# A change to a kernel

A Trainium2 kernel in Tile for eight cores. Each change is traced through the code before it is run; then its result is given, and at the end why.

## The inputs

From the reference program:

~~~python
D_MODEL = 2048
BATCH = 1
SEQ = 512
DEPTH = 1
CHUNK = 64
QBLOCK = 128
FOX_HEADS = 16
FOX_HEAD_DIM = 64
FOX_WIDTH = FOX_HEADS * FOX_HEAD_DIM
MLA_HEADS = 8
MLA_NOPE_DIM = 128
MLA_ROPE_DIM = 64
MLA_V_DIM = 128
MLA_Q_LORA = 512
MLA_KV_LORA = 256
MLA_QK_DIM = MLA_NOPE_DIM + MLA_ROPE_DIM
MLA_WIDTH = MLA_HEADS * MLA_V_DIM
ROPE_THETA = 10000.0
D_FF = 4 * D_MODEL
LN_EPS = 1e-5
RMS_EPS = 1e-6
N_ADA = 6
IN_SPLITS = (3 * FOX_WIDTH, FOX_HEADS, MLA_Q_LORA, MLA_KV_LORA, MLA_ROPE_DIM, D_MODEL, D_MODEL)
D_IN = sum(IN_SPLITS)
kernel_name = 'hybrid_fox_mla_sqrelu_block'
_drawn_inputs = setup_float32
def setup_float32(seed: int = 0) -> dict:
    key = jax.random.key(0)
    ks = jax.random.split(key, 24)
    beta = (8.0 * DEPTH) ** -0.25
    f32 = jnp.float32
    def nrm(k, shape, fan_in, mult=1.0):
        return jax.random.normal(k, shape, f32) * (fan_in ** -0.5) * mult
    def gain(k, shape):
        return 1.0 + 0.02 * jax.random.normal(k, shape, f32)
    def bias(k, shape):
        return 0.02 * jax.random.normal(k, shape, f32)
    return {
        'x': jax.random.normal(ks[0], (BATCH, SEQ, D_MODEL), f32),
        'c': jax.random.normal(ks[1], (BATCH, D_MODEL), f32),
        'w_ada': nrm(ks[2], (DEPTH, D_MODEL, N_ADA * D_MODEL), D_MODEL),
        'b_ada': bias(ks[3], (DEPTH, N_ADA * D_MODEL)),
        'w_in': nrm(ks[4], (DEPTH, D_MODEL, D_IN), D_MODEL),
        'b_forget': jax.random.uniform(ks[5], (DEPTH, FOX_HEADS), f32, minval=1.0, maxval=5.0),
        'g_q_norm': gain(ks[6], (DEPTH, MLA_Q_LORA)),
        'w_q_up': nrm(ks[7], (DEPTH, MLA_Q_LORA, MLA_HEADS * MLA_QK_DIM), MLA_Q_LORA),
        'g_kv_norm': gain(ks[8], (DEPTH, MLA_KV_LORA)),
        'w_kv_up': nrm(ks[9], (DEPTH, MLA_KV_LORA, MLA_HEADS * (MLA_NOPE_DIM + MLA_V_DIM)), MLA_KV_LORA),
        'w_branch_fox': nrm(ks[10], (DEPTH, FOX_WIDTH, D_MODEL), FOX_WIDTH),
        'w_branch_mla': nrm(ks[11], (DEPTH, MLA_WIDTH, D_MODEL), MLA_WIDTH),
        'w_out': nrm(ks[12], (DEPTH, D_MODEL, D_MODEL), D_MODEL, beta),
        'ln1_g': gain(ks[13], (DEPTH, D_MODEL)),
        'ln1_b': bias(ks[14], (DEPTH, D_MODEL)),
        'w_mlp_up': nrm(ks[15], (DEPTH, D_MODEL, D_FF), D_MODEL),
        'w_mlp_down': nrm(ks[16], (DEPTH, D_FF, D_MODEL), D_FF, beta),
        'ln2_g': gain(ks[17], (DEPTH, D_MODEL)),
        'ln2_b': bias(ks[18], (DEPTH, D_MODEL)),
    }
def setup_float32(seed=0):
    import zlib
    import numpy as np
    out = dict(_drawn_inputs(seed))
    spreads = {}
    factors = {'g_q_norm': 8.0,
     'w_q_up': 3.512,
     'g_kv_norm': 8.0,
     'ln1_g': 2.758,
     'ln1_b': 2.81,
     'ln2_g': 2.83,
     'ln2_b': 2.843}
    for name, (base, spread) in spreads.items():
        noise = np.random.default_rng([zlib.crc32(name.encode()), seed]).standard_normal(out[name].shape)
        drawn = base * np.exp(spread * noise) if base else spread * noise
        out[name] = __import__('jax').numpy.asarray(drawn.astype(out[name].dtype))
    for name, factor in factors.items():
        out[name] = (out[name] * factor).astype(out[name].dtype)
    return out
def setup_inputs():
    return {k: jnp.asarray(v).astype(jnp.bfloat16) for k, v in setup_float32(0).items()}
~~~

## The kernel

This version passes the check below. Parts that the changes do not touch are left out, as marked.

~~~python
import math
import numpy as np
import ml_dtypes
from concourse import bass, mybir
F32 = mybir.dt.float32
BF = mybir.dt.bfloat16
ACT = mybir.ActivationFunctionType
ALU = mybir.AluOpType
AX = mybir.AxisListType
GROUPS = [list(range(8))]
ALL = ("core_a", "core_b", "hbm")
P = 128
D = 2048
S = 512
ALPHA = 2.0 ** 0.25
LN_EPS = 1e-5
RMS_EPS = 1e-6
DEPTH = 3
CW = 106
# ... lines 20 to 34 left out
def _const_tables():
    bf = ml_dtypes.bfloat16
    ident = np.eye(P, dtype=np.float32)
# ... lines 38 to 45 left out
    mats = [ident, mask_f, mask_m]
# ... lines 47 to 62 left out
    tabs = np.stack([np.concatenate([cos, cos], 0), np.concatenate([sin, sin], 0), np.concatenate([cos, sin], 0)], 1)
# ... lines 64 to 66 left out
        np.eye(16, dtype=np.float32),
# ... lines 68 to 70 left out
def kernel(tc, ins, outs):
    nc = tc.nc
    mats_np, tabs_np, eye16_np, own_np, one_np = _const_tables()
    mats_d = nc.inline_tensor(mats_np, name="mats")
    tabs_d = nc.inline_tensor(tabs_np, name="tabs")
    eye_d = nc.inline_tensor(eye16_np, name="eye16")
    own_d = nc.inline_tensor(own_np, name="own")
    one_d = nc.inline_tensor(one_np, name="onevec")
    gcat = nc.dram_tensor("gcat", [8 * CW], BF)
    out = outs[0]
    with tc.sbuf_pool(name="main", bufs=1) as MP, tc.psum_pool(name="ps", bufs=1) as PS:
        def ring(shape, dtype, name):
            return MP.tile(shape, dtype, name=name, tag="w", bufs=24)
        def gbuf(name):
            return MP.tile([P, 8, 512], BF, name=name, tag="g8", bufs=4)
        def t(shape, dtype, name, bufs=1, tag=None):
            return MP.tile(shape, dtype, name=name, tag=tag or name, bufs=bufs)
        def f2(shape, dtype, name):
            return MP.tile(shape, dtype, name=name, tag="f2", bufs=10)
        def psA(shape, dtype=F32, name="psa"):
            return PS.tile(shape, dtype, name=name, tag="A", bufs=4)
        def psS(shape, dtype=F32, name="pss"):
            return PS.tile(shape, dtype, name=name, tag="S", bufs=2)
        def psT(shape, dtype=BF, name="pst"):
            return PS.tile(shape, dtype, name=name, tag="T", bufs=2)
        def exchange(dst, src, stream=None, **kw):
            with tc.collective(replica_groups=GROUPS, shared_outs=[dst], sems=1, stream=stream) as cc:
                (recv,) = cc.sems
                inc = cc.remote_dma_broadcast_einops(dst, src, remote_sem=recv, **kw)
                cc.wait_inc(recv, inc, acquire=[dst])
        mm = nc.tensor.matmul
# ... lines 102 to 113 stand in the diff
            if len(paced) >= DEPTH:
                tc.add_manual_dep(d.ins, paced[-DEPTH].ins.name,
# ... lines 116 to 121 stand in the diff
            xch.append(xt)
        def load_ada(v):
            tiles = []
            src = ins["w_ada"][0, :, bass.ds(pid * 256 + v * D, 256)].rearrange("(p k) c -> p k c", k=16)
            for h in range(2):
                a = ring([P, 8, 256], BF, f"ada{v}_{h}")
# ... lines 128 to 345 stand in the diff
        V.tensor_scalar(out=fy[:], in0=cgh[0:16, 0, :], scalar1=-1.0, scalar2=nbf[:], op0=ALU.mult, op1=ALU.add)
        fa = f2([16, S], F32, "fa")
        A.activation(fa[:], fy[:], ACT.Abs)
        A.activation(fa[:], fa[:], ACT.Exp, scale=-1.0)
        A.activation(fa[:], fa[:], ACT.Ln, bias=1.0)
        V.scalar_tensor_tensor(out=fa[:], in0=fy[:], scalar=0.0, in1=fa[:], op0=ALU.max, op1=ALU.add)
        fc = f2([16, S], F32, "fc")
        V.tensor_tensor_scan(out=fc[:], data0=ones_row[:], data1=fa[:], initial=0.0, op0=ALU.mult, op1=ALU.add)
# ... lines 354 to 358 left out
        V.tensor_tensor(out=fl[:], in0=fc[:], in1=fh[:], op=ALU.subtract)
# ... lines 360 to 365 left out
        V.tensor_reduce(out=rtot[:].rearrange("p a b -> p (a b)"), in_=rsg[:].rearrange("p r f -> p f r"), axis=AX.X, op=ALU.add)
        V.tensor_scalar(out=rtot[:, :, 0], in0=rtot[:, :, 0], scalar1=1.0 / (512 * MLA_SCALE ** 2),
                        scalar2=RMS_EPS / MLA_SCALE ** 2, op0=ALU.mult, op1=ALU.add)
        V.tensor_scalar(out=rtot[:, :, 1], in0=rtot[:, :, 1], scalar1=1.0 / 256, scalar2=RMS_EPS, op0=ALU.mult, op1=ALU.add)
# ... lines 370 to 382 stand in the diff
        rq, rkv = rbc
        tabq = f2([P, S], F32, "tabq")
        V.tensor_tensor(out=tabq[:], in0=rq[:], in1=tabs[:, 2, :], op=ALU.mult)
        def hilo(ps, scale_bc, name):
# ... lines 387 to 394 left out
        for i, src in enumerate((cgh, cgl)):
# ... lines 396 to 399 left out
        for i, src in enumerate((cgh, cgl)):
# ... lines 401 to 411 left out
        V.tensor_tensor(out=kr1[:], in0=pra[:], in1=tabs[:, 0, :], op=ALU.mult)
        V.tensor_tensor(out=kr2[:], in0=prb[:], in1=tabs[:, 1, :], op=ALU.mult)
        V.tensor_tensor(out=kr[:], in0=kr1[:], in1=kr2[:], op=ALU.add)
# ... lines 415 to 419 left out
        V.tensor_tensor(out=qr[:], in0=pqr[:], in1=tabq[:], op=ALU.mult)
# ... lines 421 to 427 left out
        ybuf = [t([P, 2, 256], BF, f"y{h}") for h in range(2)]
        def attend(kind, qi, half):
            w = (qi + 1) * P
            qs = slice(qi * P, qi * P + P)
            sp = psS([P, S], F32, "sp")
# ... lines 433 to 459 left out
            for kb in range(qi + 1):
                mm(yp[:], vv[:, kb, :], pT[:, kb, :], start=kb == 0, stop=kb == qi)
            o = slice((qi % 2) * P, (qi % 2) * P + P)
            if kind < 2:
                r = slice(64 * kind, 64 * kind + 64)
# ... lines 465 to 489 stand in the diff
                        mm(gp[:, j, :], wg[2 * s + dt // 8][:, dt % 8, j * P:(j + 1) * P], uT[dt // 4][:, dt % 4, hs],
                           start=dt == 0, stop=dt == 15)
                ge = f2([P, 2, 256], F32, "ge")
                A.activation(ge[:], gp[:], ACT.Exp, scale=-1.0)
                V.tensor_scalar(out=ge[:], in0=ge[:], scalar1=1e18, scalar2=None, op0=ALU.min)
                A.activation(ge[:], ge[:], ACT.Ln, bias=1.0)
                A.activation(tg[half][:, 2 * s:2 * s + 2, :], ge[:], ACT.Exp, scale=-1.0)
        mgb = []
        def branch(half):
            m = []
            for s in range(2):
                bp = psA([P, 2, 256], name="bp")
                for j in range(2):
                    for r in range(8):
                        mm(bp[:, j, :], wbr[s][:, r, j * P:(j + 1) * P], yg[half][:, r, s * 256:s * 256 + 256], start=r == 0, stop=r == 7)
                mt = t([P, 2, 256], BF, f"mt{s}", bufs=2)
                V.tensor_tensor(out=mt[:], in0=bp[:], in1=tg[half][:, 2 * s:2 * s + 2, :], op=ALU.mult)
                m.append(mt)
            ml = t([P, 2, 256], BF, "ml", bufs=2)
            V.tensor_tensor(out=ml[:], in0=m[0][:], in1=m[1][:], op=ALU.add)
# ... lines 510 to 519 stand in the diff
        s2p = t([P, 2], F32, "s2p")
        V.scalar_tensor_tensor(out=s2p[:], in0=mp2[:, 1, :], scalar=1.0, in1=vec[:, :, 4], op0=ALU.add, op1=ALU.add)
        gpr = t([P, 2], F32, "gpr")
        V.tensor_tensor(out=gpr[:], in0=vec[:, :, 6], in1=s2p[:], op=ALU.mult)
        bpr = t([P, 2], F32, "bpr")
# ... lines 525 to 530 stand in the diff
        def out_ln(half):
            hs = slice(half * 256, half * 256 + 256)
            op = psA([P, 2, 256], name="op")
            for j in range(2):
# ... lines 535 to 539 left out
            for j in range(2):
                V.scalar_tensor_tensor(out=z[:, j, :], in0=op[:, j, :], scalar=g1h[:, j:j + 1], in1=xaT[:, j, hs], op0=ALU.mult, op1=ALU.add)
            zq = t([P, 2, 256], BF, "zq", tag=("knl", "qnl")[half])
            V.tensor_tensor(out=zq[:], in0=z[:], in1=z[:], op=ALU.mult)
            sp = psS([P, 4], F32, "stp")
# ... lines 545 to 551 stand in the diff
            exchange(sg[:], st[:], stream="st", repeat="R p f -> S p R f")
            tot = t([P, 4], F32, "tot", bufs=2)
            V.tensor_reduce(out=tot[:], in_=sg[:].rearrange("p r f -> p f r"), axis=AX.X, op=ALU.add)
            V.tensor_scalar(out=tot[:], in0=tot[:], scalar1=1.0 / D, scalar2=None, op0=ALU.mult)
            m2 = t([P, 2], F32, "m2", bufs=2)
            V.tensor_tensor(out=m2[:], in0=tot[:, 0:2], in1=tot[:, 0:2], op=ALU.mult)
            V.tensor_tensor(out=m2[:], in0=tot[:, 2:4], in1=m2[:], op=ALU.subtract)
            sc4 = t([P, 4], F32, f"sc4{half}")
            A.activation(m2[:], m2[:], ACT.Ln, bias=epsc[:])
# ... lines 561 to 571 stand in the diff
            V.tensor_tensor(out=t1[:], in0=z[:], in1=rb, op=ALU.mult)
            V.tensor_tensor(out=t1[:], in0=t1[:], in1=nb, op=ALU.add)
            u2 = t([P, 2, 256], BF, "u2", tag=f"qa{half}")
            for j in range(2):
                A.activation(u2[:, j, :], t1[:, j, :], ACT.Identity, bias=bpr[:, j:j + 1], scale=gpr[:, j:j + 1])
# ... lines 577 to 584 stand in the diff
                hp = psA([P, 256], name="hp")
                for k in range(16):
                    mm(hp[:], w1[k // 2][:, k % 2, ht * P:(ht + 1) * P], ug[half][:, k // 2, (k % 2) * 256:(k % 2) * 256 + 256],
                       start=k == 0, stop=k == 15)
                rl = t([P, 256], BF, "rl", bufs=3)
                A.activation(rl[:], hp[:], ACT.Relu)
                V.tensor_tensor(out=hT[half][:, ht, :], in0=rl[:], in1=rl[:], op=ALU.mult)
        up(0)
        scw = ring([P, 16, P], BF, "scw")
        GP.tensor_copy(scw[:], scb[:, :, 0].unsqueeze(2).broadcast_to([P, 16, P]))
        g2p = psS([P, 256], F32, "g2p")
        for k in range(16):
            mm(g2p[:], scw[:, k, :], ada[5][k // 8][:, k % 8, :], start=k == 0, stop=k == 15)
        g2 = t([P, 256], F32, "g2")
        V.tensor_tensor(out=g2[:], in0=g2p[:], in1=bc4[:, 4, :], op=ALU.add)
        ga = f2([P, 2, 256], F32, "ga")
        V.tensor_scalar(out=ga[:], in0=bc4[:, 0:2, :], scalar1=ALPHA, scalar2=None, op0=ALU.mult)
        x1 = ring([P, 4, 256], F32, "x1")
        for b in range(4):
            zt = psT([P, 2, P], BF, "zt")
            for j in range(2):
                nc.tensor.transpose(out=zt[:, j, :], in_=zz[b // 2][:, j, (b % 2) * P:(b % 2) * P + P], identity=ident)
            s4 = rstd1[b // 2]
            V.tensor_scalar(out=x1[:, b, :], in0=zt[:].rearrange("p a b -> p (a b)"), scalar1=s4[:, b % 2:b % 2 + 1],
                            scalar2=s4[:, 2 + b % 2:3 + b % 2], op0=ALU.mult, op1=ALU.add)
            V.tensor_tensor(out=x1[:, b, :], in0=x1[:, b, :], in1=ga[:, 0, :], op=ALU.mult)
            V.tensor_tensor(out=x1[:, b, :], in0=x1[:, b, :], in1=ga[:, 1, :], op=ALU.add)
        up(1)
        def down(b):
            half = b // 2
            ts = slice((b % 2) * P, (b % 2) * P + P)
            part = ring([P, 8, 256], BF, f"part{b}")
            for ch in range(4):
                dp = psA([P, 512], name="dp")
                for ht in range(8):
                    mm(dp[:], hT[half][:, ht, ts], w2[ht][:, ch * 512:(ch + 1) * 512], start=ht == 0, stop=ht == 7)
                dst = part[:, 2 * ch:2 * ch + 2, :].rearrange("p a b -> p (a b)")
                if ch % 2 == 0:
                    A.copy(dst, dp[:])
                else:
                    V.tensor_copy(dst, dp[:])
            rv = ring([P, 8, 256], BF, f"rv{b}")
            exchange(rv[:], part[:], stream=f"d{b % 2}", rearrange="R p S f -> S p R f")
            a1 = f2([P, 4, 256], BF, "a1")
            V.tensor_tensor(out=a1[:], in0=rv[:, 0:4, :], in1=rv[:, 4:8, :], op=ALU.add)
            a2 = t([P, 2, 256], BF, "a2", tag=("kr", "qr")[b % 2])
            V.tensor_tensor(out=a2[:], in0=a1[:, 0:2, :], in1=a1[:, 2:4, :], op=ALU.add)
            a3 = t([P, 256], F32, "a3", tag=("vf", "vm")[b % 2])
            V.tensor_tensor(out=a3[:], in0=a2[:, 0, :], in1=a2[:, 1, :], op=ALU.add)
            V.tensor_tensor(out=a3[:], in0=a3[:], in1=g2[:], op=ALU.mult)
            st = t([P, 2], F32, "st2", bufs=2)
# ... lines 636 to 648 left out
            A.activation(m2[:], m2[:], ACT.Ln, bias=epsc[:])
            A.activation(rs[:], m2[:], ACT.Exp, scale=-0.5)
            V.tensor_scalar(out=r[:], in0=r[:], scalar1=tot[:, 0:1], scalar2=rs[:], op0=ALU.subtract, op1=ALU.mult)
            V.tensor_tensor(out=r[:], in0=r[:], in1=bc4[:, 2, :], op=ALU.mult)
            ob = t([P, 256], BF, "ob", bufs=2)
            V.tensor_tensor(out=ob[:], in0=r[:], in1=bc4[:, 3, :], op=ALU.add)
            og = ring([P, 8, 256], BF, f"og{b}")
            exchange(og[:], ob[:], stream=f"d{b % 2}", repeat="R p f -> S p R f")
            nc.sync.dma_start(out=out[0, b * P:(b + 1) * P, :], in_=og[:].rearrange("p r f -> p (r f)"))
        for b in range(4):
            down(b)
~~~

## The check

Each version is built for the chip and then run in the instruction-level simulator with its race detector on. The run must end, and the outputs must be finite and agree with the reference within bounds. A version can fail by a data race, a semaphore race, a deadlock, NaN or inf, wrong values, a read of memory that it has not written, or a refusal by the build. The simulator fills memory that was never written with NaN and refuses most reads of bytes that still belong to an earlier tile. Tile gives a tile its slot at its first write; tiles of one tag take their slots in the order in which the code first writes them, while other ready work may be reordered; a deadlock over slots is found when the kernel is built.

## Change 1, to the kernel above

~~~diff
--- before.py
+++ after.py
@@ -102,12 +102,9 @@
         V = nc.vector
         A = nc.scalar
         GP = nc.gpsimd
+        EN = mybir.EngineType
         A.preload_act_table_set("natural_log_exp_and_others")
         pid = nc.sync.partition_id()
-        cT = t([P, 16], BF, "cT")
-        A.dma_start(out=cT[:], in_=ins["c"][0, :].rearrange("(p k) -> p k", p=P))
-        xv = ins["x"][0].rearrange("(b p) d -> p b d", p=P)
-        xch = []
         paced = []
         def wload(dst, src, eng=None):
             d = (eng or nc.sync).dma_start(out=dst, in_=src)
@@ -116,6 +113,8 @@
                                   mybir.DependencyInfo(mybir.DependencyClass.Sync, mybir.DependencyReason.DATA), reason="paced load")
             paced.append(d)
             return d
+        xv = ins["x"][0].rearrange("(b p) d -> p b d", p=P)
+        xch = []
         def load_x(j, eng=None):
             xt = ring([P, 4, 512], BF, f"x{j}")
             wload(xt[:], xv[:, :, j * 512:(j + 1) * 512], eng)
@@ -128,218 +127,237 @@
                 wload(a[:], src[:, 8 * h:8 * h + 8, :])
                 tiles.append(a)
             return tiles
-        def load_win(col, width, name, maker=ring, per=P):
-            wt = maker([P, 16, width], BF, name)
-            src = ins["w_in"][0, :, bass.ds(col, width)].rearrange("(k p) c -> p k c", p=P)
-            wload(wt[:], src)
+        def load_win(col, width, name):
+            wt = ring([P, 16, width], BF, name)
+            wload(wt[:], ins["w_in"][0, :, bass.ds(col, width)].rearrange("(k p) c -> p k c", p=P))
             return wt
-        mats = t([P, 5, P], BF, "mats_sb")
-        A.dma_start(out=mats[:], in_=mats_d[:])
-        ident = mats[:, 0, :]
-        load_x(0, A)
         ada = {}
-        ada[1] = load_ada(1)
-        ada[0] = load_ada(0)
-        rows = t([8, 256], BF, "rows")
-        nc.sync.dma_start(out=rows[0:6, :], in_=ins["b_ada"][0].rearrange("(v d) -> v d", v=6)[:, bass.ds(pid * 256, 256)])
-        wc = load_win(pid * CW + 3072, CW, "wc")
-        load_x(1)
-        load_x(2)
-        load_x(3)
-        wk = load_win(pid * P + 1024, P, "wk")
-        wq = load_win(pid * P, P, "wq")
-        wv = load_win(pid * P + 2048, P, "wv")
-        A.dma_start(out=rows[6:7, :], in_=ins["ln1_g"][:, :])
-        A.dma_start(out=rows[7:8, :], in_=ins["ln1_b"][:, :])
-        GP.dma_start(out=gcat[0:16], in_=one_d[0:16])
-        GP.dma_start(out=gcat[784:848], in_=one_d[784:848])
-        GP.dma_start(out=gcat[16:528], in_=ins["g_q_norm"][0, :])
-        GP.dma_start(out=gcat[528:784], in_=ins["g_kv_norm"][0, :])
-        gown = t([CW, 1], BF, "gown")
-        nc.sync.dma_start(out=gown[:], in_=gcat[bass.ds(pid * CW, CW)].unsqueeze(1))
-        own = t([CW, 1, 2], BF, "own")
-        nc.sync.dma_start(out=own[:], in_=own_d[:, bass.ds(pid, 1), :])
-        bfor = t([16, 1], BF, "bfor")
-        nc.sync.dma_start(out=bfor[:], in_=ins["b_forget"][0, :].unsqueeze(1))
-        onehot = t([P, 2], F32, "onehot")
-        nc.sync.dma_start(out=onehot[64:80, :], in_=eye_d[:, bass.ds(pid * 2, 2)])
-        nc.sync.dma_start(out=onehot[96:112, :], in_=eye_d[:, bass.ds(pid * 2, 2)])
-        ones_bf = t([P, 1], BF, "ones_bf")
-        V.memset(ones_bf[:], 1.0)
-        epsc = t([P, 1], F32, "epsc")
-        V.memset(epsc[:], LN_EPS)
-        ones_f = t([P, P], F32, "ones_f")
-        V.memset(ones_f[:], 1.0)
-        ones_row = f2([16, S], F32, "ones_row")
-        V.memset(ones_row[:], 1.0)
-        th = t([P, 16], F32, "th")
-        A.activation(th[:], cT[:], ACT.Exp, scale=-1.0)
-        sc = t([P, 16], F32, "sc")
-        V.tensor_scalar(out=sc[:], in0=th[:], scalar1=1e30, scalar2=1.0, op0=ALU.min, op1=ALU.add)
-        V.reciprocal(sc[:], sc[:])
-        V.tensor_tensor(out=sc[:], in0=sc[:], in1=cT[:], op=ALU.mult)
-        scb = t([P, 16, 2], BF, "scb")
-        V.tensor_copy(scb[:, :, 0], sc[:])
-        V.tensor_tensor(out=scb[:, :, 1], in0=sc[:], in1=scb[:, :, 0], op=ALU.subtract)
-        vps = psT([P, 2, 8], BF, "vps")
-        for j in range(2):
-            nc.tensor.transpose(out=vps[:, j, :], in_=rows[:, j * P:(j + 1) * P], identity=mats[0:8, 0, 0:8])
-        vec = t([P, 2, 8], F32, "vec")
-        V.tensor_copy(vec[:], vps[:])
-        def mod_cols(vs, name):
-            ps = psS([P, len(vs), 2, 2], F32, name + "p")
-            for i, v in enumerate(vs):
-                for j in range(2):
-                    for k in range(16):
-                        mm(ps[:, i, j, :], ada[v][k // 8][:, k % 8, j * P:(j + 1) * P], scb[:, k, :], start=k == 0, stop=k == 15)
-            sums = t([P, len(vs), 2], F32, name)
-            V.tensor_reduce(out=sums[:], in_=ps[:], axis=AX.X, op=ALU.add)
-            return sums
-        mps = mod_cols((1, 0), "mod0")
-        ms = t([P, 4], F32, "ms")
-        V.scalar_tensor_tensor(out=ms[:, 0:2], in0=mps[:, 0, :], scalar=1.0, in1=vec[:, :, 1], op0=ALU.add, op1=ALU.add)
-        V.tensor_tensor(out=ms[:, 2:4], in0=mps[:, 1, :], in1=vec[:, :, 0], op=ALU.add)
-        mg = t([P, 8, 4], F32, "mg")
-        exchange(mg[:], ms[:], repeat="R p f -> S p R f")
-        xT = []
-        for j in range(4):
-            xt = ring([P, 4, S], BF, f"xT{j}")
-            xT.append(xt)
-            for i in range(4):
-                xp = psT([P, S], BF, "xp")
-                for b in range(4):
-                    nc.tensor.transpose(out=xp[:, b * P:(b + 1) * P], in_=xch[j][:, b, i * P:(i + 1) * P], identity=ident)
-                if i % 2 == 0:
-                    V.tensor_copy(xt[:, i, :], xp[:])
-                else:
-                    A.copy(xt[:, i, :], xp[:])
-        shl = t([P, 8, 2, 2], BF, "shl")
-        V.tensor_copy(shl[:, :, :, 0], mg[:, :, 2:4])
-        V.tensor_tensor(out=shl[:, :, :, 1], in0=mg[:, :, 2:4], in1=shl[:, :, :, 0], op=ALU.subtract)
-        whi = ring([P, 16, CW], BF, "whi")
-        wlo = ring([P, 16, CW], BF, "wlo")
-        uT = []
-        pc = psA([P, S], name="pc")
-        pk = psA([P, S], name="pk")
-        pq = psA([P, S], name="pq")
-        for j in range(4):
-            ds4 = slice(4 * j, 4 * j + 4)
-            wf = f2([P, 2, 2, CW], F32, "wf")
-            V.tensor_tensor(out=wf[:], in0=wc[:, ds4, :].rearrange("p (a b) c -> p a b c", a=2),
-                            in1=mg[:, 2 * j:2 * j + 2, 0:2].unsqueeze(3).broadcast_to([P, 2, 2, CW]), op=ALU.mult)
-            wf3 = wf[:].rearrange("p a b c -> p (a b) c")
-            A.copy(whi[:, ds4, :], wf3)
-            V.tensor_tensor(out=wlo[:, ds4, :], in0=wf3, in1=whi[:, ds4, :], op=ALU.subtract)
-            for i in range(4):
-                dt = 4 * j + i
-                mm(pc[0:CW, :], whi[:, dt, :], xT[j][:, i, :], start=dt == 0, stop=False)
-                mm(pc[0:CW, :], wlo[:, dt, :], xT[j][:, i, :], start=False, stop=dt == 15)
-        cbp = psS([P, 2], F32, "cbp")
-        for dt in range(16):
-            mm(cbp[0:CW, :], wc[:, dt, :], shl[:, dt // 2, dt % 2, :], start=dt == 0, stop=dt == 15)
-        cb = t([CW, 1], F32, "cb")
-        V.tensor_reduce(out=cb[:], in_=cbp[0:CW, :], axis=AX.X, op=ALU.add)
-        gof = t([CW, 1], F32, "gof")
-        V.tensor_copy(gof[:], gown[:])
-        cv = f2([CW, S], F32, "cv")
-        V.tensor_scalar(out=cv[:], in0=pc[0:CW, :], scalar1=cb[:], scalar2=gof[:], op0=ALU.add, op1=ALU.mult)
-        csq = f2([CW, S], BF, "csq")
-        A.activation(csq[:], pc[0:CW, :], ACT.Square, bias=cb[:])
-        chi = t([CW, S], BF, "cs")
-        A.copy(chi[:], cv[:])
-        clo = t([CW, S], BF, "rkv")
-        V.tensor_tensor(out=clo[:], in0=cv[:], in1=chi[:], op=ALU.subtract)
-        cgh = gbuf("cgh")
-        cgl = gbuf("cgl")
-        exchange(cgh[0:CW], chi[:], stream="h0", repeat="R p f -> S p R f")
-        exchange(cgl[0:CW], clo[:], stream="h1", repeat="R p f -> S p R f")
-        rsp = psS([P, 4, 2], F32, "rsp")
-        for b in range(4):
-            mm(rsp[:, b, :], csq[:, b * P:(b + 1) * P], own[:, 0, :], start=True, stop=True)
-        rss = t([P, 8], F32, "rss")
-        V.tensor_copy(rss[:], rsp[:].rearrange("p a b -> p (a b)"))
-        rsg = t([P, 8, 8], F32, "rsg")
-        exchange(rsg[:], rss[:], stream="st", repeat="R p f -> S p R f")
-        for j in range(4):
-            ut = ring([P, 4, S], BF, f"uT{j}")
-            uT.append(ut)
-            for i in range(4):
-                dt = 4 * j + i
-                s1 = mg[:, dt // 2, dt % 2:dt % 2 + 1]
-                s2 = mg[:, dt // 2, 2 + dt % 2:3 + dt % 2]
-                if i < 3:
-                    V.tensor_scalar(out=ut[:, i, :], in0=xT[j][:, i, :], scalar1=s1, scalar2=s2, op0=ALU.mult, op1=ALU.add)
-                else:
-                    A.activation(ut[:, i, :], xT[j][:, i, :], ACT.Identity, bias=s2, scale=s1)
-            for w, p in ((wk, pk), (wq, pq)):
+        with tc.manual_schedule(engines={EN.SP, EN.PE, EN.DVE, EN.Activation}):
+            cT = t([P, 16], BF, "cT")
+            A.dma_start(out=cT[:], in_=ins["c"][0, :].rearrange("(p k) -> p k", p=P))
+            mats = t([P, 5, P], BF, "mats_sb")
+            A.dma_start(out=mats[:], in_=mats_d[:])
+            ident = mats[:, 0, :]
+            load_x(0, A)
+            rows = t([8, 256], BF, "rows")
+            A.dma_start(out=rows[6:7, :], in_=ins["ln1_g"][:, :])
+            A.dma_start(out=rows[7:8, :], in_=ins["ln1_b"][:, :])
+            bfor = t([16, 1], BF, "bfor")
+            A.dma_start(out=bfor[:], in_=ins["b_forget"][0, :].unsqueeze(1))
+            GP.dma_start(out=gcat[0:16], in_=one_d[0:16])
+            GP.dma_start(out=gcat[784:848], in_=one_d[784:848])
+            GP.dma_start(out=gcat[16:528], in_=ins["g_q_norm"][0, :])
+            GP.dma_start(out=gcat[528:784], in_=ins["g_kv_norm"][0, :])
+            ada[1] = load_ada(1)
+            nc.sync.dma_start(out=rows[0:6, :], in_=ins["b_ada"][0].rearrange("(v d) -> v d", v=6)[:, bass.ds(pid * 256, 256)])
+            own = t([CW, 1, 2], BF, "own")
+            nc.sync.dma_start(out=own[:], in_=own_d[:, bass.ds(pid, 1), :])
+            ada[0] = load_ada(0)
+            gown = t([CW, 1], BF, "gown")
+            nc.sync.dma_start(out=gown[:], in_=gcat[bass.ds(pid * CW, CW)].unsqueeze(1))
+            onehot = t([P, 2], F32, "onehot")
+            nc.sync.dma_start(out=onehot[64:80, :], in_=eye_d[:, bass.ds(pid * 2, 2)])
+            nc.sync.dma_start(out=onehot[96:112, :], in_=eye_d[:, bass.ds(pid * 2, 2)])
+            wc = load_win(pid * CW + 3072, CW, "wc")
+            load_x(1)
+            load_x(2)
+            load_x(3)
+            wk = load_win(pid * P + 1024, P, "wk")
+            wq = load_win(pid * P, P, "wq")
+            wv = load_win(pid * P + 2048, P, "wv")
+            ones_bf = t([P, P], BF, "ones_bf")
+            V.memset(ones_bf[:], 1.0)
+            epsc = t([P, 1], F32, "epsc")
+            V.memset(epsc[:], LN_EPS)
+            ones_row = f2([16, S], F32, "ones_row")
+            V.memset(ones_row[:], 1.0)
+            qa = [t([112, S], BF, f"qa{h}") for h in range(2)]
+            ka = [t([112, S], BF, f"ka{h}") for h in range(2)]
+            for h in range(2):
+                GP.memset(qa[h][64:96, :], 0.0)
+                GP.memset(ka[h][64:96, :], 0.0)
+            th = t([P, 16], F32, "th")
+            A.activation(th[:], cT[:], ACT.Exp, scale=-1.0)
+            sc = t([P, 16], F32, "sc")
+            V.tensor_scalar(out=sc[:], in0=th[:], scalar1=1e30, scalar2=1.0, op0=ALU.min, op1=ALU.add)
+            V.reciprocal(sc[:], sc[:])
+            V.tensor_tensor(out=sc[:], in0=sc[:], in1=cT[:], op=ALU.mult)
+            scb = t([P, 16, 2], BF, "scb")
+            V.tensor_copy(scb[:, :, 0], sc[:])
+            V.tensor_tensor(out=scb[:, :, 1], in0=sc[:], in1=scb[:, :, 0], op=ALU.subtract)
+            xT = [ring([P, 4, S], BF, f"xT{j}") for j in range(4)]
+            def transpose_x(j):
+                for i in range(4):
+                    xp = psT([P, S], BF, "xp")
+                    for b in range(4):
+                        nc.tensor.transpose(out=xp[:, b * P:(b + 1) * P], in_=xch[j][:, b, i * P:(i + 1) * P], identity=ident)
+                    if i % 2 == 0:
+                        V.tensor_copy(xT[j][:, i, :], xp[:])
+                    else:
+                        A.copy(xT[j][:, i, :], xp[:])
+            transpose_x(0)
+            def mod_cols(vs, name):
+                ps = psS([P, len(vs), 2, 2], F32, name + "p")
+                for i, v in enumerate(vs):
+                    for j in range(2):
+                        for k in range(16):
+                            mm(ps[:, i, j, :], ada[v][k // 8][:, k % 8, j * P:(j + 1) * P], scb[:, k, :], start=k == 0, stop=k == 15)
+                sums = t([P, len(vs), 2], F32, name)
+                V.tensor_reduce(out=sums[:], in_=ps[:], axis=AX.X, op=ALU.add)
+                return sums
+            vps = psT([P, 2, 8], BF, "vps")
+            for j in range(2):
+                nc.tensor.transpose(out=vps[:, j, :], in_=rows[:, j * P:(j + 1) * P], identity=mats[0:8, 0, 0:8])
+            vec = t([P, 2, 8], F32, "vec")
+            V.tensor_copy(vec[:], vps[:])
+            mps = mod_cols((1, 0), "mod0")
+            ms = t([P, 4], F32, "ms")
+            V.scalar_tensor_tensor(out=ms[:, 0:2], in0=mps[:, 0, :], scalar=1.0, in1=vec[:, :, 1], op0=ALU.add, op1=ALU.add)
+            V.tensor_tensor(out=ms[:, 2:4], in0=mps[:, 1, :], in1=vec[:, :, 0], op=ALU.add)
+            mg = t([P, 8, 4], F32, "mg")
+            exchange(mg[:], ms[:], repeat="R p f -> S p R f")
+            gof = t([CW, 1], F32, "gof")
+            V.tensor_copy(gof[:], gown[:])
+            whi = ring([P, 16, CW], BF, "whi")
+            wlo = ring([P, 16, CW], BF, "wlo")
+            pc = psA([P, S], name="pc")
+            pk = psA([P, S], name="pk")
+            pq = psA([P, S], name="pq")
+            def split_w(j):
+                ds4 = slice(4 * j, 4 * j + 4)
+                wf = f2([P, 2, 2, CW], F32, "wf")
+                V.tensor_tensor(out=wf[:], in0=wc[:, ds4, :].rearrange("p (a b) c -> p a b c", a=2),
+                                in1=mg[:, 2 * j:2 * j + 2, 0:2].unsqueeze(3).broadcast_to([P, 2, 2, CW]), op=ALU.mult)
+                wf3 = wf[:].rearrange("p a b c -> p (a b) c")
+                A.copy(whi[:, ds4, :], wf3)
+                V.tensor_tensor(out=wlo[:, ds4, :], in0=wf3, in1=whi[:, ds4, :], op=ALU.subtract)
+            def c_part(j):
                 for i in range(4):
                     dt = 4 * j + i
-                    mm(p[:], w[:, dt, :], ut[:, i, :], start=dt == 0, stop=dt == 15)
-        qa = [t([112, S], BF, f"qa{h}") for h in range(2)]
-        ka = [t([112, S], BF, f"ka{h}") for h in range(2)]
-        for h in range(2):
-            GP.memset(qa[h][64:96, :], 0.0)
-            GP.memset(ka[h][64:96, :], 0.0)
-            for base in (64, 96):
-                GP.tensor_copy(qa[h][base:base + 16, :], onehot[base:base + 16, h:h + 1].broadcast_to([16, S]))
-        for h in range(2):
-            A.activation(qa[h][0:64, :], pq[64 * h:64 * h + 64, :], ACT.Copy, scale=0.125)
-            V.tensor_copy(ka[h][0:64, :], pk[64 * h:64 * h + 64, :])
-        pv = psA([P, 4, P], name="pv")
-        for b in range(4):
+                    mm(pc[0:CW, :], whi[:, dt, :], xT[j][:, i, :], start=dt == 0, stop=False)
+                    mm(pc[0:CW, :], wlo[:, dt, :], xT[j][:, i, :], start=False, stop=dt == 15)
+            transpose_x(1)
+            split_w(0)
+            c_part(0)
+            shl = t([P, 8, 2, 2], BF, "shl")
+            V.tensor_copy(shl[:, :, :, 0], mg[:, :, 2:4])
+            V.tensor_tensor(out=shl[:, :, :, 1], in0=mg[:, :, 2:4], in1=shl[:, :, :, 0], op=ALU.subtract)
+            split_w(1)
+            transpose_x(2)
+            c_part(1)
+            cbp = psS([P, 2], F32, "cbp")
             for dt in range(16):
-                mm(pv[:, b, :], uT[dt // 4][:, dt % 4, b * P:(b + 1) * P], wv[:, dt, :], start=dt == 0, stop=dt == 15)
-        vf = t([P, 4, P], BF, "vf")
-        V.tensor_copy(vf[:], pv[:])
-        wg = []
-        for s in range(2):
-            src = ins["w_in"][0, :, bass.ds(pid * 256 + 3920 + s * D, 256)].rearrange("(k p) c -> p k c", p=P)
+                mm(cbp[0:CW, :], wc[:, dt, :], shl[:, dt // 2, dt % 2, :], start=dt == 0, stop=dt == 15)
+            cb = t([CW, 1], F32, "cb")
+            V.tensor_reduce(out=cb[:], in_=cbp[0:CW, :], axis=AX.X, op=ALU.add)
+            split_w(2)
+            transpose_x(3)
+            c_part(2)
+            split_w(3)
+            c_part(3)
+            uT = [ring([P, 4, S], BF, f"uT{j}") for j in range(4)]
+            def make_u(j):
+                for i in range(4):
+                    dt = 4 * j + i
+                    s1 = mg[:, dt // 2, dt % 2:dt % 2 + 1]
+                    s2 = mg[:, dt // 2, 2 + dt % 2:3 + dt % 2]
+                    if i < 3:
+                        V.tensor_scalar(out=uT[j][:, i, :], in0=xT[j][:, i, :], scalar1=s1, scalar2=s2, op0=ALU.mult, op1=ALU.add)
+                    else:
+                        A.activation(uT[j][:, i, :], xT[j][:, i, :], ACT.Identity, bias=s2, scale=s1)
+            def kq_part(j):
+                for w, p in ((wk, pk), (wq, pq)):
+                    for i in range(4):
+                        dt = 4 * j + i
+                        mm(p[:], w[:, dt, :], uT[j][:, i, :], start=dt == 0, stop=dt == 15)
+            make_u(0)
+            make_u(1)
+            kq_part(0)
+            cv = f2([CW, S], F32, "cv")
+            V.tensor_scalar(out=cv[:], in0=pc[0:CW, :], scalar1=cb[:], scalar2=gof[:], op0=ALU.add, op1=ALU.mult)
+            csq = f2([CW, S], BF, "csq")
+            A.activation(csq[:], pc[0:CW, :], ACT.Square, bias=cb[:])
+            chi = t([CW, S], BF, "cs")
+            A.copy(chi[:], cv[:])
+            clo = t([CW, S], BF, "rkv")
+            V.tensor_tensor(out=clo[:], in0=cv[:], in1=chi[:], op=ALU.subtract)
+            cgh = gbuf("cgh")
+            cgl = gbuf("cgl")
+            exchange(cgh[0:CW], chi[:], stream="h0", repeat="R p f -> S p R f")
+            rsp = psS([P, 4, 2], F32, "rsp")
+            for b in range(4):
+                mm(rsp[:, b, :], csq[:, b * P:(b + 1) * P], own[:, 0, :], start=True, stop=True)
+            rss = t([P, 8], F32, "rss")
+            V.tensor_copy(rss[:], rsp[:].rearrange("p a b -> p (a b)"))
+            rsg = t([P, 8, 8], F32, "rsg")
+            exchange(rsg[:], rss[:], stream="st", repeat="R p f -> S p R f")
+            exchange(cgl[0:CW], clo[:], stream="h1", repeat="R p f -> S p R f")
+            make_u(2)
+            kq_part(1)
+            make_u(3)
+            kq_part(2)
+            kq_part(3)
             for h in range(2):
-                w = ring([P, 8, 256], BF, f"wg{s}_{h}")
-                wload(w[:], src[:, 8 * h:8 * h + 8, :])
-                wg.append(w)
-        wqu = t([P, 5, 256], BF, "wqu")
-        GP.memset(wqu[:, 0, :], 0.0)
-        nc.sync.dma_start(out=wqu[16:CW, 0, 0:192], in_=ins["w_q_up"][0, 0:90, :])
-        nc.sync.dma_start(out=wqu[0:CW, 1:4, 0:192], in_=ins["w_q_up"][0, 90:408, :].rearrange("(r p) c -> p r c", p=CW))
-        nc.sync.dma_start(out=wqu[0:104, 4, 0:192], in_=ins["w_q_up"][0, 408:512, :])
-        wkv = t([P, 4, 256], BF, "wkv")
-        GP.memset(wkv[:, 0, :], 0.0)
-        GP.memset(wkv[:, 3, :], 0.0)
-        nc.sync.dma_start(out=wkv[104:CW, 0, :], in_=ins["w_kv_up"][0, 0:2, :])
-        nc.sync.dma_start(out=wkv[0:CW, 1:3, :], in_=ins["w_kv_up"][0, 2:214, :].rearrange("(r p) c -> p r c", p=CW))
-        nc.sync.dma_start(out=wkv[0:42, 3, :], in_=ins["w_kv_up"][0, 214:256, :])
-        tabs = t([P, 3, S], BF, "tabs_sb")
-        nc.sync.dma_start(out=tabs[:], in_=tabs_d[:])
-        xs = f2([P, 4, 256], BF, "xs")
-        nc.sync.dma_start(out=xs[:], in_=xv[:, :, bass.ds(pid * 256, 256)])
-        wbr = []
-        for nme in ("w_branch_fox", "w_branch_mla"):
-            w = ring([P, 8, 256], BF, nme)
-            wload(w[:], ins[nme][0].rearrange("(k p) c -> p k c", p=P))
-            wbr.append(w)
-        wo = []
-        for h in range(2):
-            w = ring([P, 8, 256], BF, f"wo{h}")
-            wload(w[:], ins["w_out"][0, h * 1024:(h + 1) * 1024, :].rearrange("(k p) c -> p k c", p=P))
-            wo.append(w)
-        for v in (2, 4, 3):
-            ada[v] = load_ada(v)
-        w1 = []
-        for h in range(8):
-            w = ring([P, 2, 1024], BF, f"w1_{h}")
-            wload(w[:], ins["w_mlp_up"][0, h * 256:(h + 1) * 256, :].rearrange("(k p) c -> p k c", p=P))
-            w1.append(w)
-        ada[5] = load_ada(5)
-        bc4 = t([P, 5, 256], BF, "bc4")
-        for i, nme in enumerate(("ln1_g", "ln1_b", "ln2_g", "ln2_b")):
-            nc.sync.dma_start(out=bc4[:, i, :], in_=ins[nme][0, :].partition_broadcast(P))
-        nc.sync.dma_start(out=bc4[:, 4, :], in_=ins["b_ada"][0, bass.ds(pid * 256 + 5 * D, 256)].partition_broadcast(P))
-        w2 = []
-        for h in range(8):
-            w = ring([P, D], BF, f"w2_{h}")
-            wload(w[:], ins["w_mlp_down"][0, h * P:(h + 1) * P, :])
-            w2.append(w)
+                for base in (64, 96):
+                    GP.tensor_copy(qa[h][base:base + 16, :], onehot[base:base + 16, h:h + 1].broadcast_to([16, S]))
+            for h in range(2):
+                A.activation(qa[h][0:64, :], pq[64 * h:64 * h + 64, :], ACT.Copy, scale=0.125)
+                V.tensor_copy(ka[h][0:64, :], pk[64 * h:64 * h + 64, :])
+            pv = psA([P, 4, P], name="pv")
+            for b in range(4):
+                for dt in range(16):
+                    mm(pv[:, b, :], uT[dt // 4][:, dt % 4, b * P:(b + 1) * P], wv[:, dt, :], start=dt == 0, stop=dt == 15)
+            vf = t([P, 4, P], BF, "vf")
+            V.tensor_copy(vf[:], pv[:])
+            wqu = t([P, 5, 256], BF, "wqu")
+            GP.memset(wqu[:, 0, :], 0.0)
+            nc.sync.dma_start(out=wqu[16:CW, 0, 0:192], in_=ins["w_q_up"][0, 0:90, :])
+            nc.sync.dma_start(out=wqu[0:CW, 1:4, 0:192], in_=ins["w_q_up"][0, 90:408, :].rearrange("(r p) c -> p r c", p=CW))
+            nc.sync.dma_start(out=wqu[0:104, 4, 0:192], in_=ins["w_q_up"][0, 408:512, :])
+            wkv = t([P, 4, 256], BF, "wkv")
+            GP.memset(wkv[:, 0, :], 0.0)
+            GP.memset(wkv[:, 3, :], 0.0)
+            nc.sync.dma_start(out=wkv[104:CW, 0, :], in_=ins["w_kv_up"][0, 0:2, :])
+            nc.sync.dma_start(out=wkv[0:CW, 1:3, :], in_=ins["w_kv_up"][0, 2:214, :].rearrange("(r p) c -> p r c", p=CW))
+            nc.sync.dma_start(out=wkv[0:42, 3, :], in_=ins["w_kv_up"][0, 214:256, :])
+            tabs = t([P, 3, S], BF, "tabs_sb")
+            nc.sync.dma_start(out=tabs[:], in_=tabs_d[:])
+            xs = f2([P, 4, 256], BF, "xs")
+            nc.sync.dma_start(out=xs[:], in_=xv[:, :, bass.ds(pid * 256, 256)])
+            wg = []
+            for s in range(2):
+                src = ins["w_in"][0, :, bass.ds(pid * 256 + 3920 + s * D, 256)].rearrange("(k p) c -> p k c", p=P)
+                for h in range(2):
+                    w = ring([P, 8, 256], BF, f"wg{s}_{h}")
+                    wload(w[:], src[:, 8 * h:8 * h + 8, :])
+                    wg.append(w)
+            bc4 = t([P, 5, 256], BF, "bc4")
+            for i, nme in enumerate(("ln1_g", "ln1_b", "ln2_g", "ln2_b")):
+                nc.sync.dma_start(out=bc4[:, i, :], in_=ins[nme][0, :].partition_broadcast(P))
+            nc.sync.dma_start(out=bc4[:, 4, :], in_=ins["b_ada"][0, bass.ds(pid * 256 + 5 * D, 256)].partition_broadcast(P))
+            wbr = []
+            for nme in ("w_branch_fox", "w_branch_mla"):
+                w = ring([P, 8, 256], BF, nme)
+                wload(w[:], ins[nme][0].rearrange("(k p) c -> p k c", p=P))
+                wbr.append(w)
+            wo = []
+            for h in range(2):
+                w = ring([P, 8, 256], BF, f"wo{h}")
+                wload(w[:], ins["w_out"][0, h * 1024:(h + 1) * 1024, :].rearrange("(k p) c -> p k c", p=P))
+                wo.append(w)
+            for v in (2, 4, 3):
+                ada[v] = load_ada(v)
+            w1 = []
+            for h in range(8):
+                w = ring([P, 2, 1024], BF, f"w1_{h}")
+                wload(w[:], ins["w_mlp_up"][0, h * 256:(h + 1) * 256, :].rearrange("(k p) c -> p k c", p=P))
+                w1.append(w)
+            ada[5] = load_ada(5)
+            w2 = []
+            for h in range(8):
+                w = ring([P, D], BF, f"w2_{h}")
+                wload(w[:], ins["w_mlp_down"][0, h * P:(h + 1) * P, :])
+                w2.append(w)
         nbf = t([16, 1], F32, "nbf")
         V.tensor_scalar(out=nbf[:], in0=bfor[:], scalar1=-1.0, scalar2=None, op0=ALU.mult)
         fy = f2([16, S], F32, "fy")
@@ -370,13 +388,17 @@
         rroot = t([P, 4, 2], F32, "rroot")
         A.activation(rroot[:], rtot[:], ACT.Ln)
         A.activation(rroot[:], rroot[:], ACT.Exp, scale=-0.5)
+        rhl = t([P, 2, 4, 2], BF, "rhl")
+        V.tensor_copy(rhl[:, 0], rroot[:])
+        V.tensor_tensor(out=rhl[:, 1], in0=rroot[:], in1=rhl[:, 0], op=ALU.subtract)
         rbc = []
         for i in range(2):
-            dgr = f2([P, 4, P], F32, "dgr")
-            V.tensor_tensor(out=dgr[:], in0=ident.unsqueeze(1).broadcast_to([P, 4, P]),
-                            in1=rroot[:, :, i].unsqueeze(2).broadcast_to([P, 4, P]), op=ALU.mult)
             rp = psA([P, S], name="rp")
-            mm(rp[:], ones_f[:], dgr[:].rearrange("p a b -> p (a b)"), start=True, stop=True)
+            for e in range(2):
+                dgr = f2([P, 4, P], BF, "dgr")
+                V.tensor_tensor(out=dgr[:], in0=ident.unsqueeze(1).broadcast_to([P, 4, P]),
+                                in1=rhl[:, e, :, i].unsqueeze(2).broadcast_to([P, 4, P]), op=ALU.mult)
+                mm(rp[:], ones_bf[:], dgr[:].rearrange("p a b -> p (a b)"), start=e == 0, stop=e == 1)
             rb = f2([P, S], F32, "rb")
             A.copy(rb[:], rp[:])
             rbc.append(rb)
@@ -465,25 +487,10 @@
                 V.tensor_copy(ybuf[half][r, 0, o], yp[r, :])
             else:
                 A.copy(ybuf[half][:, 1, o], yp[:])
-        yg = []
-        for half in range(2):
-            for kind in range(3):
-                for qi in (2 * half, 2 * half + 1):
-                    attend(kind, qi, half)
-            g = gbuf(f"yg{half}")
-            yg.append(g)
-            exchange(g[:].rearrange("p r (t f) -> p r t f", t=2), ybuf[half][:], stream=f"h{half}",
-                     repeat="R p t f -> S p R t f")
-        xaT = ring([P, 2, S], F32, "xaT")
-        for j in range(2):
-            xp = psT([P, S], BF, "xp")
-            for b in range(4):
-                nc.tensor.transpose(out=xp[:, b * P:(b + 1) * P], in_=xs[:, b, j * P:(j + 1) * P], identity=ident)
-            A.activation(xaT[:, j, :], xp[:], ACT.Copy, scale=ALPHA)
         tg = [ring([P, 4, 256], F32, f"tg{h}") for h in range(2)]
-        def gates(half):
+        def gates(half, ss=(0, 1)):
             hs = slice(half * 256, half * 256 + 256)
-            for s in range(2):
+            for s in ss:
                 gp = psA([P, 2, 256], name="gp")
                 for j in range(2):
                     for dt in range(16):
@@ -510,10 +517,18 @@
             g = gbuf(f"mgb{half}")
             mgb.append(g)
             exchange(g[:].rearrange("p r (t f) -> p r t f", t=2), ml[:], stream=f"h{half}", repeat="R p t f -> S p R t f")
+        yg = []
+        def attention(half):
+            for kind in range(3):
+                for qi in (2 * half, 2 * half + 1):
+                    attend(kind, qi, half)
+            g = gbuf(f"yg{half}")
+            yg.append(g)
+            exchange(g[:].rearrange("p r (t f) -> p r t f", t=2), ybuf[half][:], stream=f"h{half}",
+                     repeat="R p t f -> S p R t f")
+        attention(0)
+        attention(1)
         gates(0)
-        branch(0)
-        gates(1)
-        branch(1)
         mp2 = mod_cols((2, 4, 3), "mod1")
         g1h = t([P, 2], F32, "g1h")
         V.tensor_tensor(out=g1h[:], in0=mp2[:, 0, :], in1=vec[:, :, 2], op=ALU.add)
@@ -525,6 +540,12 @@
         V.tensor_tensor(out=bpr[:], in0=vec[:, :, 7], in1=s2p[:], op=ALU.mult)
         V.tensor_tensor(out=bpr[:], in0=bpr[:], in1=vec[:, :, 3], op=ALU.add)
         V.tensor_tensor(out=bpr[:], in0=bpr[:], in1=mp2[:, 2, :], op=ALU.add)
+        xaT = ring([P, 2, S], F32, "xaT")
+        for j in range(2):
+            xp = psT([P, S], BF, "xp")
+            for b in range(4):
+                nc.tensor.transpose(out=xp[:, b * P:(b + 1) * P], in_=xs[:, b, j * P:(j + 1) * P], identity=ident)
+            A.activation(xaT[:, j, :], xp[:], ACT.Copy, scale=ALPHA)
         zz = []
         ug = []
         rstd1 = []
@@ -545,7 +566,7 @@
             for i, src in enumerate((z, zq)):
                 for b in range(2):
                     for j in range(2):
-                        mm(sp[:, 2 * i + b:2 * i + b + 1], src[:, j, b * P:(b + 1) * P], ones_bf[:], start=j == 0, stop=j == 1)
+                        mm(sp[:, 2 * i + b:2 * i + b + 1], src[:, j, b * P:(b + 1) * P], ones_bf[:, 0:1], start=j == 0, stop=j == 1)
             st = t([P, 4], F32, "st", bufs=2)
             V.tensor_copy(st[:], sp[:])
             sg = t([P, 8, 4], F32, "sg", bufs=2)
@@ -561,11 +582,15 @@
             A.activation(sc4[:, 0:2], m2[:], ACT.Exp, scale=-0.5)
             V.scalar_tensor_tensor(out=sc4[:, 2:4], in0=tot[:, 0:2], scalar=-1.0, in1=sc4[:, 0:2], op0=ALU.mult, op1=ALU.mult)
             rstd1.append(sc4)
-            dg = f2([P, 4, P], F32, "dg")
-            for i in range(4):
-                V.tensor_scalar(out=dg[:, i, :], in0=ident, scalar1=sc4[:, i:i + 1], scalar2=None, op0=ALU.mult)
+            schl = t([P, 2, 4], BF, "schl", bufs=2)
+            V.tensor_copy(schl[:, 0], sc4[:])
+            V.tensor_tensor(out=schl[:, 1], in0=sc4[:], in1=schl[:, 0], op=ALU.subtract)
             bp = psS([P, 4, P], F32, "bcp")
-            mm(bp[:].rearrange("p a b -> p (a b)"), ones_f[:], dg[:].rearrange("p a b -> p (a b)"), start=True, stop=True)
+            for e in range(2):
+                dg = f2([P, 4, P], BF, "dg")
+                V.tensor_tensor(out=dg[:], in0=ident.unsqueeze(1).broadcast_to([P, 4, P]),
+                                in1=schl[:, e].unsqueeze(2).broadcast_to([P, 4, P]), op=ALU.mult)
+                mm(bp[:].rearrange("p a b -> p (a b)"), ones_bf[:], dg[:].rearrange("p a b -> p (a b)"), start=e == 0, stop=e == 1)
             t1 = f2([P, 2, 256], F32, "t1")
             rb = bp[:, 0:2, :].rearrange("p a b -> p (a b)").unsqueeze(1).broadcast_to([P, 2, 256])
             nb = bp[:, 2:4, :].rearrange("p a b -> p (a b)").unsqueeze(1).broadcast_to([P, 2, 256])
@@ -577,8 +602,13 @@
             g = gbuf(f"ug{half}")
             ug.append(g)
             exchange(g[:].rearrange("p r (t f) -> p r t f", t=2), u2[:], stream=f"h{half}", repeat="R p t f -> S p R t f")
-        out_ln(0)
-        out_ln(1)
+        with tc.manual_schedule(engines={EN.PE}):
+            branch(0)
+            gates(1, (0,))
+            out_ln(0)
+            gates(1, (1,))
+            branch(1)
+            out_ln(1)
         hT = [ring([P, 8, 256], BF, f"hT{h}") for h in range(2)]
         def up(half):
             for ht in range(8):
~~~

### Trace

1. The diff, in order:
 - Hunks 1-2 (`@@ -102`, `@@ -116`): `EN` added; `cT` moved; `xv`, `xch` moved below `wload`.
 - Hunk 3: the front part is wrapped in `tc.manual_schedule(engines={SP, PE, DVE, Activation})`. Loads, transposes, `split_w`, `c_part`, `make_u` and `kq_part` are interleaved by hand. `ones_f` is gone, `ones_bf` is [128,128] BF, the `qa`/`ka` memsets come earlier, and the `bc4` loads precede `wbr`. Tags "w", "f2", "A", "S", "T", "g8".
 - Hunk 4: `rbc` uses `rhl` [P,2,4,2] and two BF `dgr` tiles per `rp`.
 - Hunks 5-6: `attention(half)`; `gates` takes `ss`; calls become `attention(0)`, `attention(1)`, `gates(0)`.
 - Hunk 7: `xaT` is built after `bpr`.
 - Hunks 8-9: `ones_bf[:, 0:1]`; `schl` and two BF `dg` tiles feed `bcp`.
 - Hunk 10: a PE manual block holds `branch(0)` to `out_ln(1)`.

2. Names. `load_x` reads `xv` and `xch`, both defined before its first call. `load_ada` uses `pid`, set above. `mod_cols` is defined inside the `with`, which opens no Python scope, and it is called again later. `qa`, `ka`, `vf`, `tabs`, `xs` likewise stay visible. `ones_f` had its printed uses in the `rp` and `bcp` matmuls, and both are replaced. Some unchanged lines are left out and give no verdict.

3. Are rows read before they are written? The `vps` transpose reads `rows` 0-7: SP writes 0:6 and ACT writes 6 and 7, all before it in code. `onehot` partitions 64:80 and 96:112 are filled by SP and read by the GP copies at those bases. The `qa` memset of 64:96 precedes the copies to 64:80 and 96:112; rows 80:96 stay zero. The code order of writes to 64:80 is memset, then copy, and Tile tracks the overlapping pair. `gown` reads `gcat` after four GP writes covering 0:848 without a gap: 0-16, 16-528, 528-784, 784-848.

4. Can the fixed order on PE, DVE and ACT form a cycle? First trip: `transpose_x(0)` needs `x0` and `mats`. With "T" at 2 buffers, the third `xp` waits for the first copy on DVE, whose earlier work is memsets and the `sc` chain from `cT`. ACT issues its DMAs, then the `Exp`, then its `xp` copies. No wait points forward.
 Next, PE does `vps` and `mod0p`; DVE does `vec`, `mps`, `ms`; the `mg` exchange depends only on those. PE `transpose_x(1)` is drained by copies placed before `split_w(0)` on DVE and ACT. `c_part(0)` then reads `whi` and `wlo` columns 0:4, just written.

5. Middle and last trips. DVE does `shl`, then `split_w(1)`, then the `transpose_x(2)` copies; PE does `transpose_x(2)`, `c_part(1)`, `cbp`. DVE's `cb` follows and needs `cbp`, whose inputs `shl` and `wc` are ready. `split_w(2)`, `transpose_x(3)`, `c_part(2)`, `split_w(3)`, `c_part(3)` repeat the pattern. `pc` starts at dt 0 and stops on the `wlo` matmul at dt 15, so the accumulation is unchanged. `kq_part(j)` always follows `make_u(j)`. `rsp` needs `csq`, and ACT issues that after `make_u(1)`. This order is acyclic.

6. PSUM. Tag "A": `pc`, `pk`, `pq`, `pv` fill four banks. `pk` and `pq` are separate tiles, so their groups share no bank and alternating between them is harmless. Tag "S" holds `mod0p`, `cbp`, `rsp` in turn, each drained on DVE. In `cbp` and `rsp`, each group closes before another starts.

7. Tag "w", 24 slots. First writes: `x0`, four `ada`, `wc`, `x1`-`x3`, `wk`, `wq`, `wv` make 12; four `xT`, `whi`, `wlo`, four `uT` make 22. Two `wg` loads fill the ring, and the third reuses a dead slot such as `x0` or `ada[1]`. The SP loads continue to 54 tiles at `w2_7`.
 Does SP, now in order, wait for ever? After the front work 18 tiles are dead, so loads up to `w1_5` fit: 4 `uT` + 4 `wg` + 2 + 2 + 6 `ada` + 6 `w1` = 24. `w1_6` then waits on `mod1`, while `tg0` also wants a slot.

8. Counted as one strict sequence through `w2_7` before `tg`, the live set would be 36, above 24. The earlier version has the same loads, 24 slots, the same consumers and `tg` written after `w2` in code, and it builds. So a strict reading of the order cannot be what decides; a later writer on another engine must obtain a slot ahead of stalled loads. The new block pins the order per named engine. The SP loads were already in code order and paced by `DEPTH = 3`. The only SP instructions printed after the block are the output stores. `mod_cols((2, 4, 3), "mod1")` needs only `ada` and `scb`, and it now stands before `branch`, so its six slots return sooner. This count leaves a real doubt: no printed line shows which queue `exchange` uses, or how a stalled manual SP stream competes with `tg`.

9. `bc4`, `tabs`, `xs`, `wqu` and `wkv` precede the loads that stall, so attention does not wait behind `w1`. `xs` holds one of ten "f2" slots until `xaT`; it is read later in code than before, and no printed chain makes the others wait on it.

10. Hi/lo operands. `rhl[:, e, :, i].unsqueeze(2)` is [P,4,1], broadcast to [P,4,P]. Multiplying by 0/1 in BF is exact. Two matmuls accumulate with `start=e == 0, stop=e == 1`. The sum keeps about 16 bits of `rroot`, ample against BF results. `schl[:, e]` is [P,4], and [P,4,P] flattens to 512 columns, one bank. All-ones [128,128] BF is a legal stationary operand. `ones_bf[:, 0:1]` keeps the statistics matmul's N = 1.

11. PE block two: `branch(0)` needs `yg0` and `tg[0]`; `gates(1, (0,))` writes `tg[1]` 0:2. `out_ln(0)` needs `mgb0`, `g1h`, `xaT`, and mid-way the `st` exchange before `bcp`. Nothing feeding that exchange stands later on PE. `gates(1, (1,))` writes `tg[1]` 2:4 before `branch(1)` reads it with s = 1. "g8" order is `cgh`, `cgl`, `yg0`, `yg1`, `mgb0`, `ug0`, `mgb1`, `ug1`. With four slots, `mgb0` and `ug0` can take those of `cgh` and `cgl`, `mgb1` that of `yg0`, and `ug1` that of `yg1` or `mgb0`, whose readers come earlier on PE. Streams `h0` and `h1` keep one order on every core.

12. Forecast: no certain fault is printed. The riskiest spot is the in-order SP stream of `w1` and `w2` against `tg` in tag "w", a possible slot deadlock. The early `mod1` and the unchanged load sequence argue against it. The riskiest new access is `rhl`/`schl` through `ones_bf`, closed by `V.memset(ones_bf[:], 1.0)` over the whole tile. A pass is expected, with deadlock the main alternative.

Verdict before the run: it passes the check (chance of passing: 64 in 100).

### Result

The version deadlocked.

~~~text
concourse.bass_interp.DeadlockException: Deadlock detected!
Tile w2_4_668 (needed by I-669, InstDMACopy from kernel.py::110) is waiting for a slot of tag 'w' of pool 'main' (bufs=24); all of that tag's slots are held by ada5_0_656, ada5_1_658, uT0_431, uT1_432, uT2_433, uT3_434, w1_0_640, w1_1_642, w1_2_644, w1_3_646, w1_4_648, w1_5_650, w1_6_652, w1_7_654, w2_0_660, w2_1_662, w2_2_664, w2_3_666, w_branch_fox_620, w_branch_mla_622, wg1_0_610, wg1_1_612, wo0_624, wo1_626.
If the tiles on a line above must be live at the same time, raise bufs= for their tag or give some of them another tag.
Core 0, ins I-671, InstDMACopy from kernel.py::110 deadlocked waiting for instruction I-669, InstDMACopy from kernel.py::110 to start in instruction I-671
Core 0, ins I-673, InstDMACopy from kernel.py::110 deadlocked waiting for instruction I-671, InstDMACopy from kernel.py::110 to start in instruction I-673
Core 0, ins I-1117, InstActivation from kernel.py::503 deadlocked waiting for instruction I-675, InstDMACopy from kernel.py::110 to start in instruction I-1117
Core 0, ins I-1155, InstActivation from kernel.py::503 deadlocked waiting for instruction I-675, InstDMACopy from kernel.py::110 to start in instruction I-1155
Core 0, ins I-1271, InstActivation from kernel.py::548 deadlocked waiting for instruction I-1117, InstActivation from kernel.py::503 to start in instruction I-1271
Core 0, ins I-1277, InstActivation from kernel.py::548 deadlocked waiting for instruction I-1117, InstActivation from kernel.py::503 to start in instruction I-1277
Core 0, ins I-1298, InstTensorTensor from kernel.py::513 deadlocked waiting for instruction I-1117, InstActivation from kernel.py::503 to complete in instruction I-1298
Core 0, ins I-1317, InstTensorTensor from kernel.py::513 deadlocked waiting for instruction I-1155, InstActiva
~~~

## Trying a fix

`w2_4` waits for a slot of tag `w`. The 24 holders are four `uT`, two `wg1`, two branch weights, two `wo`, eight `w1`, two `ada5` and `w2_0` to `w2_3`. First writes of a tag keep code order, so the `tg` write I-1117 waits for I-675, the last `w2` load, and the `xaT` writes I-1271 and I-1277 wait for I-1117. `branch(0)` needs `tg[0]`, and `out_ln(0)` needs `mgb0` and `xaT`. The new PE block puts `gates(1, (1,))`, the last reader of `uT` and `wg1`, behind `out_ln(0)`, which closes the cycle. The last message line is cut off. Steps 8 and 12 suspected the tag but missed this edge. A repair must let `tg` and `xaT` precede `w2`; moving the `w2` loads after the block keeps the chosen PE order.

~~~diff
--- before.py
+++ after.py
@@ -354,9 +354,4 @@
                 w1.append(w)
             ada[5] = load_ada(5)
-            w2 = []
-            for h in range(8):
-                w = ring([P, D], BF, f"w2_{h}")
-                wload(w[:], ins["w_mlp_down"][0, h * P:(h + 1) * P, :])
-                w2.append(w)
         nbf = t([16, 1], F32, "nbf")
         V.tensor_scalar(out=nbf[:], in0=bfor[:], scalar1=-1.0, scalar2=None, op0=ALU.mult)
@@ -610,4 +605,9 @@
             branch(1)
             out_ln(1)
+        w2 = []
+        for h in range(8):
+            w = ring([P, D], BF, f"w2_{h}")
+            wload(w[:], ins["w_mlp_down"][0, h * P:(h + 1) * P, :])
+            w2.append(w)
         hT = [ring([P, 8, 256], BF, f"hT{h}") for h in range(2)]
         def up(half):
~~~

After `mod1`, 22 slots are live: four `uT`, four `wg`, two `wbr`, two `wo`, eight `w1`, two `ada5`. `tg[0]` and `xaT` make 24. `gates(1, (0,))` then frees two `wg` slots before `tg[1]` is written, so `out_ln(0)` can finish and the remaining gates free more for `w2`. The left-out lines of `out_ln` may use the ring, but at least one slot is spare there. A race or another wait hidden by the first deadlock is the remaining risk. Chance of passing: 80 in 100.

The patched version passed the check.

The pass confirms that the cycle is gone; the patched version was not run on a chip. The patch cures the fault and keeps the fixed PE order. It gives up the `w2` loads' place in the manual block: they now get slots after `tg` and `xaT`, so the early prefetch of `w2_0` to `w2_3` is lost. "A repair must let `tg` and `xaT` precede `w2`" is too strong: a separate tag would also end their wait on the loads.

## Why change 1 failed

The deciding rule is the check's: tiles of one tag are first written in code order, whichever engine writes them. Before the change, `gates(1)` stood ahead of `out_ln(0)`. Its matmuls need no `tg`, since `gp` is drained into `ge`, and `branch(0)` holds only two of the four "A" slots. They could run while `tg[0]` waited and free `uT` and all `wg`. The tiles live up to `w2_7` then number 22; with four `uT` and two `wg1` held, as in the change, they number 28.

On a chip. The build stops while the instructions are being ordered, so no program exists and nothing reaches a chip.

The trace in hindsight. Step 8 failed. It reached the right spot, then concluded that "a later writer on another engine must obtain a slot ahead of stalled loads". That contradicts the stated first-write order within a tag. It inferred this from the earlier version building, and took "the same consumers" as enough, without asking whether PE's order had changed.

Step 7's count to `w1_5` is right, but it ends at a wait that passes, because `mod1` waits on no `tg`. The 36 of step 8 counts tiles that can retire without `tg`.

Step 11 said nothing feeding the exchange stands later on PE. For tag "w" it checked data only, not who frees slots. Listing the last reader of each of the 24 slots, and whether that reader needs `tg[0]` or stands on PE behind something that does, would have shown the cycle. Step 12 kept deadlock only as the alternative. Its "no certain fault is printed" was false, since the cycle can be read from the printed lines, and neither the early `mod1` nor the unchanged load sequence argues against it.

To carry over. When a change fixes an engine's order or moves its work in the code, recount each shared tag: list the tiles whose last reader now stands behind a consumer of a tile first written later in that tag, and add the loads that must get slots before it.
